# Hybrid layer: mLSTM heads plus biased attention, gated merge and output norm

A Trainium2 kernel in Tile, and a series of changes to it. Each change is traced through the code, then its result is given.

The kernel first records every instruction as an `Op` in a `Recorder`, whose `depend` derives dependencies from overlapping boxes of each buffer. `issue` then simulates the five engines and the slot counts per tag for several reserves, and `run` replays the fastest order inside `tc.manual_schedule()`. The recorded work normalises the input, projects 16 chunks through a convolution into gates and scores, runs four mLSTM heads, then sixteen attention heads in pairs, and merges both through gates into an output projection with residual and norm. Most matrix products use float32r high and low parts, accumulated in PSUM banks of the tags `mm` and `x`. Working tiles share slots by tag: 51 for `u`, and 4 each for `w1280`, `w1408`, `raw`, `whi` and `wlo`.

## The inputs

The reference program's inputs, by name, type and shape:

~~~text
x: float32 [1, 512, 1024]
norm_in_g: float32 [1, 1024]
w_in: float32 [1, 1024, 12288]
gate_b: float32 [1, 2048]
conv_w: float32 [1, 4, 2048]
conv_b: float32 [1, 2048]
wq_m: float32 [1, 512, 4, 4]
wk_m: float32 [1, 512, 4, 4]
wv_m: float32 [1, 512, 4, 4]
w_if: float32 [1, 6144, 8]
b_if: float32 [1, 8]
head_norm_g: float32 [1, 2048]
skip_m: float32 [1, 2048]
w_pa: float32 [1, 1024, 1024]
w_pb: float32 [1, 2048, 1024]
w_out: float32 [1, 1024, 1024]
rel_bias: float32 [32, 16]
norm_out_g: float32 [1024]
~~~

## The kernel

This version passes the check below.

~~~python
import heapq
import math
from contextlib import ExitStack
import numpy as np
import concourse.bass as bass
import concourse.tile as tile
from concourse import mybir
from concourse._compat import with_exitstack
F32 = mybir.dt.float32
F32R = mybir.dt.float32r
I32 = mybir.dt.int32
AF = mybir.ActivationFunctionType
OP = mybir.AluOpType
P = 128
T = 512
NT = T // P
D = 1024
NK = D // P
MW = 2048
NMT = MW // P
HEADS_A = 16
HEADS_M = 4
EPS = 1e-6
NEG = -1.0e30
BIG = 1.0e30
CQ, CK, CV, CZA, CXM, CZM, COM, CG = 0, 8, 16, 24, 32, 48, 64, 80
PC_NG, PC_CW, PC_CB, PC_HG, PC_SK, PC_GB, PC_N = 0, 8, 72, 88, 104, 120, 136
class Buf:
    def __init__(self, make, tag, row, psum=False):
        self.make, self.tag, self.row, self.psum = make, tag, row, psum
        self.real, self.left, self.log = None, 0, []
    def get(self):
        if self.real is None:
            self.real = self.make()
        return self.real
class View:
    def __init__(self, buf, shadow, chain=()):
        self.buf, self.shadow, self.chain = buf, shadow, chain
    def then(self, f):
        return View(self.buf, f(self.shadow), self.chain + (f,))
    def get(self):
        x = self.buf.get()
        for f in self.chain:
            x = f(x)
        return x
    def __getitem__(self, key):
        return self.then(lambda x: x[key])
    def rearrange(self, *a, **k):
        return self.then(lambda x: x.rearrange(*a, **k))
    def to_broadcast(self, s):
        return self.then(lambda x: x.to_broadcast(s))
    def bitcast(self, d):
        return self.then(lambda x: x.bitcast(d))
    @property
    def cols(self):
        return math.prod(self.shadow.shape[1:])
    def box(self):
        ap = self.shadow.ap
        if self.buf.psum:
            return 0, 1, 0, 1
        if self.buf.row is None:
            o = self.shadow.offset
            return 0, 1, o, o + 1 + sum(s * (n - 1) for s, n in ap)
        p, f = divmod(self.shadow.offset, self.buf.row)
        return p, p + ap[0][1], f, f + 1 + sum(s * (n - 1) for s, n in ap[1:])
class Op:
    def __init__(self, eng, fn, args, kw, prio):
        self.eng, self.fn, self.args, self.kw, self.prio = eng, fn, args, kw, prio
        self.need, self.users, self.allocs = {}, [], []
        self.ready = 0.0
    def __lt__(self, other):
        return id(self) < id(other)
class Recorder:
    ENGINES = ("tensor", "vector", "scalar", "gpsimd", "sync")
    def __init__(self, nc, base):
        self.nc, self.base, self.ops = nc, base, []
        self.caps, self.order = {}, {}
        self.ahead = 0
    def engine(self, name):
        rec = self
        class Proxy:
            def __getattr__(self, fn):
                return lambda *a, **k: rec.add(name, fn, a, k)
        return Proxy()
    def buf(self, make, shape, dt, tag=None, cap=1, psum=False, dram=False):
        steps, s = [], 1
        for n in reversed(shape):
            steps.insert(0, [s, n])
            s *= n
        shadow = bass.AP(tensor=self.base, offset=0, ap=steps)
        if dt != F32:
            shadow = shadow.bitcast(dt)
        if tag is not None:
            self.caps[tag] = cap
        return View(Buf(make, tag, None if dram else s // shape[0], psum), shadow)
    def add(self, eng, fn, args, kw):
        op = Op(eng, fn, args, kw, len(self.ops) - self.ahead)
        ins = [x for x in (*args[1:], *(v for k, v in kw.items() if k != "accum_out")) if isinstance(x, View)]
        outs = [x for x in (args[0], kw.get("accum_out")) if isinstance(x, View)]
        for v in ins:
            self.depend(op, v, False)
        for v in outs:
            self.depend(op, v, True)
        op.bufs = list(dict.fromkeys(v.buf for v in (*ins, *outs)))
        for b in op.bufs:
            b.left += 1
        op.cost, op.after = self.cost(op, ins, outs)
        self.ops.append(op)
    def depend(self, op, v, write):
        b, (p0, p1, f0, f1) = v.buf, v.box()
        if not b.log and b.tag is not None:
            assert write
            op.allocs.append(b)
            self.order.setdefault(b.tag, []).append(b)
            b.first = op
        elif b.tag is not None and b.first is not op:
            op.need[b.first] = True
        keep = []
        for e in b.log:
            o, w, q0, q1, g0, g1 = e
            if o is not op and (w or write) and p0 < q1 and q0 < p1 and f0 < g1 and g0 < f1:
                op.need[o] = True
                if write and p0 <= q0 and q1 <= p1 and f0 <= g0 and g1 <= f1:
                    continue
            keep.append(e)
        keep.append((op, write, p0, p1, f0, f1))
        b.log = keep
    @staticmethod
    def cost(op, ins, outs):
        if not outs:
            return 60, 100
        out, n = outs[0], outs[0].cols
        src = ins[0] if ins else out
        if op.fn == "dma_start":
            return 60, 0
        if op.eng == "tensor":
            if op.fn == "transpose":
                return 4 * 64 / 2.4 if n > 8 else 27, 250
            rate = 1 if src.shadow.dtype == F32R else 4
            if rate == 1 and n < 256:
                return 213, 250
            return max(rate * n / 2.4, 213 if rate == 4 else 0), 250
        if op.eng == "scalar":
            extra = sum(93 for k in ("scale", "bias") if isinstance(op.kw.get(k), View))
            extra += 93 if "accum_out" in op.kw else 0
            return 0.833 * n + (50 if src.buf.psum else 93) + extra, 140
        if op.eng == "gpsimd":
            return 2.0 * n + 40 if op.fn != "memset" else 0.9 * n + 30, 140
        fast = op.fn in ("tensor_scalar", "tensor_copy", "memset") and not src.buf.psum
        per = 0.52 if fast else 1.04
        if op.fn in ("bn_stats",):
            n = src.cols
        if op.fn == "reciprocal":
            per = 6.25
        if op.fn == "tensor_tensor_scan":
            per = 2.08
        return per * n + 68, 140
    def issue(self, reserve):
        todo = {}
        for op in self.ops:
            op.users, op.ready = [], 0.0
            todo[op] = len(op.need)
        for op in self.ops:
            for o in op.need:
                o.users.append(op)
        free = dict(self.caps)
        left = {b: b.left for op in self.ops for b in op.bufs}
        pending = {t: list(bs) for t, bs in self.order.items()}
        ready = {e: [] for e in self.ENGINES}
        idle = {e: 0.0 for e in self.ENGINES}
        link, hw = 0.0, 0.0
        events, seq, done = [], 0, []
        def at(t, kind, what):
            nonlocal seq
            seq += 1
            heapq.heappush(events, (t, seq, kind, what))
        def room(op):
            for b in op.allocs:
                earlier = pending[b.tag].index(b)
                if free[b.tag] < 1 + min(earlier, reserve.get(b.tag, 1 << 30)):
                    return False
            return True
        for op in self.ops:
            if not todo[op]:
                at(0.0, "ready", op)
        while events:
            now = events[0][0]
            while events and events[0][0] <= now:
                _, _, kind, what = heapq.heappop(events)
                if kind == "ready":
                    heapq.heappush(ready[what.eng], (what.prio, what))
                elif kind == "free":
                    free[what.tag] += 1
            for e in self.ENGINES:
                if idle[e] > now or not ready[e]:
                    continue
                blocked, op = [], None
                while ready[e]:
                    x = heapq.heappop(ready[e])
                    if room(x[1]):
                        op = x[1]
                        break
                    blocked.append(x)
                    if len(blocked) > 40:
                        break
                for x in blocked:
                    heapq.heappush(ready[e], x)
                if op is None:
                    continue
                for b in op.allocs:
                    free[b.tag] -= 1
                    pending[b.tag].remove(b)
                done.append(op)
                op.start = now
                end = now + op.cost
                idle[e] = end
                at(end, "idle", e)
                seen = end + op.after
                if e == "sync":
                    shape = next(x.shadow.shape for x in op.args if isinstance(x, View))
                    hw = max(hw, now) + 450
                    begin = max(link, hw + 650)
                    link = begin + max(math.prod(shape) * 4 / 359, 64)
                    seen = link + 900
                for u in op.users:
                    lag = 0 if e == u.eng == "tensor" else op.after
                    u.ready = max(u.ready, seen if e == "sync" else end + lag)
                    todo[u] -= 1
                    if not todo[u]:
                        at(max(u.ready, now), "ready", u)
                for b in op.bufs:
                    left[b] -= 1
                    if not left[b] and b.tag is not None:
                        at(seen, "free", b)
        if len(done) < len(self.ops):
            return None
        return max(idle.values()), done
    def run(self, reserves):
        best = None
        for r in reserves:
            got = self.issue(r)
            if got is not None and (best is None or got[0] < best[0]):
                best = got
        for op in best[1]:
            a = [x.get() if isinstance(x, View) else x for x in op.args]
            k = {n: x.get() if isinstance(x, View) else x for n, x in op.kw.items()}
            getattr(getattr(self.nc, op.eng), op.fn)(*a, **k)
        return best[0]
@with_exitstack
def hybrid_layer(ctx, tc, a, out):
    nc = tc.nc
    R = Recorder(nc, a["win"].tensor)
    V, A, PE, G, SP = (R.engine(e) for e in ("vector", "scalar", "tensor", "gpsimd", "sync"))
    cpool = ctx.enter_context(tc.tile_pool(name="const", bufs=1))
    upool = ctx.enter_context(tc.tile_pool(name="slots", bufs=1))
    wpool = ctx.enter_context(tc.tile_pool(name="weights", bufs=1))
    spool = ctx.enter_context(tc.tile_pool(name="small", bufs=1))
    dpool = ctx.enter_context(tc.tile_pool(name="dram", bufs=1, space=bass.MemoryType.DRAM))
    psum = ctx.enter_context(tc.tile_pool(name="psum", bufs=1, space=bass.MemoryType.PSUM))
    def tile_of(pool, shape, dt, name, tag, cap, psum=False):
        return R.buf(lambda: pool.tile(shape, dt, name=name, tag=tag, bufs=cap), shape, dt, tag, cap, psum)
    def slot(name, dt=F32):
        return tile_of(upool, [P, 516], dt, name, "u", NSLOT)
    def mm_bank(name):
        return tile_of(psum, [P, 512], F32, name, "mm", 2, True)
    def sc_bank(name):
        return tile_of(psum, [P, 512], F32, name, "x", 6, True)
    pv_bank = sc_bank
    def wide(name, dt=F32):
        return tile_of(upool, [P, 1280], dt, name, "w1280", NWIDE)
    def wide_t(name):
        return tile_of(upool, [P, 1408], F32R, name, "w1408", NWT)
    def small(name, n):
        return tile_of(spool, [P, 8], F32, name, "small", NSMALL)[:, :n]
    def const(name, shape, dt=F32):
        return R.buf(lambda: cpool.tile(shape, dt, name=name), shape, dt)
    def raw_chunk(name, p=P):
        return tile_of(wpool, [P, 1024], F32, name, "raw", NRAW)[:p]
    def dram(name, shape):
        return R.buf(lambda: dpool.tile(shape, F32, name=name), shape, F32, dram=True)
    def mm3(ps, lh, ll, rh, rl, first, last):
        PE.matmul(ps, lh, rh, start=first, stop=False)
        PE.matmul(ps, lh, rl, start=False, stop=False)
        PE.matmul(ps, ll, rh, start=False, stop=last)
    def rsqrt(v, n, name):
        y = small(name + "_y", n)
        t = small(name + "_t", n)
        V.tensor_scalar(y.bitcast(I32), v.bitcast(I32), -0.5, float(0x5F3759DF), op0=OP.mult, op1=OP.add)
        for _ in range(3):
            V.tensor_tensor(t, y, y, op=OP.mult)
            V.tensor_tensor(t, t, v, op=OP.mult)
            V.tensor_scalar(t, t, -0.5, 1.5, op0=OP.mult, op1=OP.add)
            V.tensor_tensor(y, y, t, op=OP.mult)
        return y
    xin = []
    for t in range(NT):
        xt = raw_chunk("xin")
        SP.dma_start(xt, a["x"][t * P:(t + 1) * P, :])
        xin.append(xt)
    ident = const("ident", [P, P], F32)
    SP.dma_start(ident, a["ident"])
    pc = const("pc", [P, PC_N], F32)
    SP.dma_start(pc, a["pc"])
    order = [a["win"][CXM + c] for c in range(NMT)]
    for h in range(HEADS_M):
        order += [a["win"][COM + 4 * h + c] for c in range(4)]
        order += [a["win"][CZM + 4 * h + c] for c in range(4)]
        order += [a["wpb"][h, c] for c in range(4)]
    for p in range(HEADS_A // 2):
        if p % 2 == 0:
            order += [a["win"][CV + p], a["win"][CV + p + 1]]
        order += [a["win"][c + p] for c in (CQ, CK, CZA)]
    for d in range(NK):
        order += [a["win"][CG + d], a["win"][CG + NK + d]]
    order += [a["wpa"][d] for d in range(NK)]
    ready = []
    used = [0]
    def load_weights():
        raw = raw_chunk("raw")
        SP.dma_start(raw, order[len(ready)])
        hi = tile_of(wpool, [P, 1024], F32R, "whi", "whi", NHL)
        lo = tile_of(wpool, [P, 1024], F32R, "wlo", "wlo", NHL)
        A.activation(hi, raw, AF.Copy)
        V.tensor_sub(lo, raw, hi.bitcast(F32))
        ready.append((hi, lo))
    def weights(ahead=NAHEAD):
        while len(ready) < min(len(order), used[0] + 1 + ahead):
            load_weights()
        used[0] += 1
        return ready[used[0] - 1]
    xs = []
    for t in range(NT):
        sq = tile_of(wpool, [P, 1024], F32, "sq", "whi", NHL)
        ss = small("ss", 1)
        A.activation(sq, xin[t], AF.Square, accum_out=ss)
        ms = small("ms", 1)
        V.tensor_scalar(ms, ss, 1.0 / D, EPS, op0=OP.mult, op1=OP.add)
        r = rsqrt(ms, 1, "rx")
        V.tensor_scalar(xin[t], xin[t], r, None, op0=OP.mult)
        xs.append(xin[t])
    xh, xl = [], []
    for k in range(NK):
        ps = sc_bank("xT")
        for t in range(NT):
            PE.transpose(ps[:, t * P:(t + 1) * P], xs[t][:, k * P:(k + 1) * P], ident)
        h = slot("xh", F32R)[:, :T]
        l = slot("xl", F32R)[:, :T]
        g = pc[:, PC_NG + k:PC_NG + k + 1]
        A.activation(h, ps, AF.Copy, scale=g)
        V.scalar_tensor_tensor(l, ps, g, h.bitcast(F32), op0=OP.mult, op1=OP.subtract)
        xh.append(h)
        xl.append(l)
    def proj_t(name):
        hi, lo = weights()
        ps = mm_bank(name)
        for k in range(NK):
            c = slice(k * P, (k + 1) * P)
            mm3(ps, hi[:, c], lo[:, c], xh[k], xl[k], k == 0, k == NK - 1)
        return ps
    def proj_n(name):
        hl = [weights(), weights(NAHEAD - 1)]
        for t in range(NT):
            ps = mm_bank(name)[:, :256]
            tt = slice(t * P, (t + 1) * P)
            for k in range(NK):
                hi, lo = hl[k // 4]
                c = slice((k % 4) * 256, (k % 4 + 1) * 256)
                mm3(ps, xh[k][:, tt], xl[k][:, tt], hi[:, c], lo[:, c], k == 0, k == NK - 1)
            yield t, ps
    half = const("half", [P, 96], F32)
    V.tensor_scalar(half[:, 0:80], pc[:, PC_CW:PC_CW + 80], 0.5, None, op0=OP.mult)
    hs = const("hs", [P, 48], F32)
    V.tensor_scalar(hs, pc[:, PC_HG:PC_HG + 48], 0.5, None, op0=OP.mult)
    cmask = const("cmask", [P, P], F32)
    SP.dma_start(cmask, a["cmask"])
    bif = const("bif", [4, 2], F32)
    SP.dma_start(bif, a["bif"])
    def conv_silu(xm, ct):
        c = slot("conv")[:, :T]
        w = lambda j: half[:, ct * 4 + j:ct * 4 + j + 1]
        V.tensor_scalar(c, xm[:, 0:T], w(0), half[:, 64 + ct:65 + ct], op0=OP.mult, op1=OP.add)
        for j in range(1, 4):
            V.scalar_tensor_tensor(c, xm[:, j:j + T], w(j), c, op0=OP.mult, op1=OP.add)
        th = slot("cth")[:, :T]
        A.activation(th, c, AF.Tanh)
        V.scalar_tensor_tensor(c, th, 1.0, c, op0=OP.add, op1=OP.mult)
        return c
    def split(src, name, n=T):
        h = slot(name + "h", F32R)[:, :n]
        l = slot(name + "l", F32R)[:, :n]
        A.activation(h, src, AF.Copy)
        V.tensor_sub(l, src, h.bitcast(F32))
        return h, l
    ust = [[slot("ust", F32R)[:, :512].rearrange("p (c m) -> p c m", c=4) for _ in range(4)] for _ in range(2)]
    def fold_gates():
        for m in range(2):
            for q in range(4):
                G.memset(ust[m][q].bitcast(F32), 0.0)
        wrep = []
        brow = slot("brow")[:, :192].rearrange("p (n c o) -> p n c o", n=3, o=4)
        SP.dma_start(brow, a["brow"])
        for n in range(3):
            w = slot("wrep")[:, :512].rearrange("p (c o g) -> p c o g", c=NMT, o=4)
            SP.dma_start(w, a["wrep"][n])
            V.tensor_mul(w, w, brow[:, n, :, :, None].to_broadcast([P, NMT, 4, 8]))
            wrep.append(w)
        for m, ns in ((0, (0, 1)), (1, (2,))):
            u = slot("usum")[:, :128].rearrange("p (c g) -> p c g", c=NMT)
            first = True
            for n in ns:
                for o in range(4):
                    if first:
                        V.tensor_copy(u, wrep[n][:, :, o, :])
                        first = False
                    else:
                        V.tensor_add(u, u, wrep[n][:, :, o, :])
            for q in range(4):
                for g in range(2):
                    src = u[:, 4 * q:4 * q + 4, 4 * g:4 * g + 4]
                    uh = ust[m][q][:, :, 32 * g:32 * g + 4]
                    V.tensor_copy(uh, src)
                    V.tensor_sub(ust[m][q][:, :, 64 + 32 * g:68 + 32 * g], src, uh.bitcast(F32))
    def block_mats(names, h):
        out_ = []
        for n in names:
            b = slot(n)[:, :512]
            SP.dma_start(b, a[n][h])
            out_.append(b)
        return out_
    def fold_qk(h):
        bq, bk = block_mats(("bqt", "bkt"), h)
        ps = sc_bank("M")
        for c in range(4):
            cc = slice(c * P, (c + 1) * P)
            PE.matmul(ps[:, cc], bk[:, cc], bq[:, cc], start=True, stop=True)
        Mh, Ml = slot("Mh", F32R)[:, :512], slot("Ml", F32R)[:, :512]
        sc = 512.0 ** -0.5
        A.activation(Mh, ps, AF.Copy, scale=sc)
        V.scalar_tensor_tensor(Ml, ps, sc, Mh.bitcast(F32), op0=OP.mult, op1=OP.subtract)
        return Mh, Ml
    xmd = dram("xmd", [NMT, P, T])
    sxd = dram("sxd", [NMT, P, T])
    gps = pv_bank("gates")
    sps = None
    sraw = []
    for ct in range(NMT):
        h, c = divmod(ct, 4)
        ps = proj_t("xm")
        if c == 0:
            Mh, Ml = fold_qk(h)
            sps = [sc_bank("S") for _ in range(3)]
        m = slot("xm")[:, :T + 3]
        G.memset(m[:, 0:3], 0.0)
        A.activation(m[:, 3:], ps, AF.Copy)
        SP.dma_start(xmd[ct], m[:, 3:])
        xc = conv_silu(m, ct)
        ch, cl = split(xc, "xc")
        s = slot("sx")[:, :T]
        V.tensor_scalar(s, xc, hs[:, 16 + ct:17 + ct], None, op0=OP.mult)
        SP.dma_start(sxd[ct], s)
        ps = sc_bank("kp")
        cc = slice(c * P, (c + 1) * P)
        mm3(ps, Mh[:, cc], Ml[:, cc], ch, cl, True, True)
        kh, kl = split(ps, "kp")
        mh, ml = split(m[:, 3:], "xm")
        if ct == 0:
            fold_gates()
        for i, (w, x) in enumerate(((1, mh), (1, ml), (0, ch), (0, cl))):
            PE.matmul(gps, ust[w][ct // 4][:, ct % 4, :], x, start=ct == 0 and i == 0,
                      stop=ct == NMT - 1 and i == 3)
        for j in range(NT):
            t0 = j * P
            q0 = min(t0, T - 256)
            b, o = ((0, 0), (1, 0), (2, 0), (2, 256))[j]
            ss = slice(t0, t0 + P)
            mm3(sps[b][:, o:o + T - q0], kh[:, ss], kl[:, ss], ch[:, q0:], cl[:, q0:], c == 0 and j < 3, c == 3 and j != 2)
        if c == 3:
            sr = wide("sraw")
            A.activation(sr[:, 0:512], sps[0], AF.Copy)
            A.activation(sr[:, 512:896], sps[1][:, :384], AF.Copy)
            A.activation(sr[:, 896:1152], sps[2][:, :256], AF.Copy)
            A.activation(sr[:, 1152:1280], sps[2][:, 384:], AF.Copy)
            sraw.append(sr)
    def row(name, dt=F32):
        return slot(name, dt)[:4, :T]
    s1, s2, li, f = row("s1"), row("s2"), row("li"), row("f")
    V.tensor_copy(s2, gps[96:100])
    V.tensor_add(f, gps[32:36], s2)
    V.tensor_scalar(f, f, bif[:, 1:2], None, op0=OP.add)
    V.tensor_copy(s1, gps[64:68])
    V.tensor_add(li, gps[0:4], s1)
    V.tensor_scalar(li, li, bif[:, 0:1], None, op0=OP.add)
    nab, ex, u1, lnu, d1, t1 = (row(n) for n in ("nab", "ex", "u1", "lnu", "d1", "t1"))
    V.scalar_tensor_tensor(nab, f, -1.0, f, op0=OP.mult, op1=OP.min)
    A.activation(ex, nab, AF.Exp)
    V.tensor_scalar(u1, ex, 1.0, None, op0=OP.add)
    A.activation(lnu, u1, AF.Ln)
    V.scalar_tensor_tensor(d1, u1, -1.0, ex, op0=OP.add, op1=OP.subtract)
    V.tensor_scalar(t1, ex, 0.5, -1.0, op0=OP.mult, op1=OP.add)
    V.tensor_mul(d1, d1, t1)
    V.tensor_add(lnu, lnu, d1)
    lf = row("lf")
    V.scalar_tensor_tensor(lf, f, 0.0, lnu, op0=OP.min, op1=OP.subtract)
    ones = row("ones")
    G.memset(ones, 1.0)
    bb, aa, AA, em = row("bb"), row("aa"), row("AA"), row("em")
    V.tensor_tensor_scan(bb, ones, lf, 0.0, op0=OP.mult, op1=OP.add)
    V.tensor_sub(aa, li, bb)
    V.tensor_tensor_scan(AA, aa, aa, 0.0, op0=OP.max, op1=OP.max)
    V.tensor_add(em, bb, AA)
    A.activation(em, em, AF.Exp, scale=-1.0)
    ps = sc_bank("aT")
    for t in range(NT):
        tt = slice(t * P, (t + 1) * P)
        PE.transpose(ps[:, 8 * t:8 * t + 4], aa[:, tt], ident[:4, :4])
        PE.transpose(ps[:, 8 * t + 4:8 * t + 8], em[:, tt], ident[:4, :4])
    aT = const("aT", [P, NT, 2, 4], F32)
    V.tensor_copy(aT.rearrange("p t w h -> p (t w h)"), ps[:, :32])
    Ah, Al = row("Ah", F32R), row("Al", F32R)
    A.activation(Ah, AA, AF.Copy)
    V.tensor_sub(Al, AA, Ah.bitcast(F32))
    selr = const("selr", [4, 4, P], F32)
    SP.dma_start(selr, a["sel"])
    sel = const("sel", [4, 4, P], F32R)
    V.tensor_copy(sel, selr)
    ym = [None] * NK
    def gate_o(h):
        th = [slot("tho")[:, :T] for _ in range(NT)]
        for c in range(2):
            for t, ps in proj_n("om"):
                A.activation(th[t][:, 256 * c:256 * c + 256], ps, AF.Tanh, scale=0.5)
        return th
    def silu2(ps, name):
        z = slot(name)[:, :T]
        A.activation(z, ps, AF.Tanh, scale=0.5)
        V.scalar_tensor_tensor(z, z, 1.0, ps, op0=OP.add, op1=OP.mult)
        return z
    def head(h):
        bv, = block_mats(("bv",), h)
        ps = sc_bank("Abc")
        PE.matmul(ps, sel[:, h, :], Ah, start=True, stop=False)
        PE.matmul(ps, sel[:, h, :], Al, start=False, stop=True)
        Abc = slot("Abc")[:, :T]
        A.activation(Abc, ps, AF.Copy)
        wh, wl = wide_t("Wh"), wide_t("Wl")
        sr = sraw[h]
        off = (0, 512, 896, 1152)
        for j in range(NT):
            t0 = j * P
            n = T - t0
            aj = aT[:, j, 0, h:h + 1]
            e = slot("E")[:, :n]
            V.scalar_tensor_tensor(e[:, :P], Abc[:, t0:t0 + P], aj, cmask, op0=OP.subtract, op1=OP.max)
            A.activation(e[:, :P], e[:, :P], AF.Exp, scale=-1.0)
            if n > P:
                A.activation(e[:, P:], Abc[:, t0 + P:], AF.Exp, scale=-1.0, bias=aj)
            oo = slice(off[j], off[j] + n)
            V.tensor_mul(e, sr[:, oo], e)
            A.activation(wh[:, oo], e, AF.Copy)
            V.tensor_sub(wl[:, oo], e, wh[:, oo].bitcast(F32))
        xm = []
        for c in range(4):
            x_ = slot("xmr")[:, :T]
            SP.dma_start(x_, xmd[4 * h + c])
            xm.append(x_)
        vh, vl = [], []
        for s in range(NT):
            ps = sc_bank("v")
            for c in range(4):
                cc = slice(c * P, (c + 1) * P)
                PE.matmul(ps[:, cc], xm[c][:, s * P:(s + 1) * P], bv[:, cc], start=True, stop=True)
            v1, v2 = slot("vh", F32R)[:, :514], slot("vl", F32R)[:, :514]
            G.memset(v1[:, 512:].bitcast(F32), 1.0)
            G.memset(v2[:, 512:].bitcast(F32), 0.0)
            A.activation(v1[:, :512], ps, AF.Copy)
            V.tensor_sub(v2[:, :512], ps, v1[:, :512].bitcast(F32))
            vh.append(v1)
            vl.append(v2)
        tho = gate_o(h)
        mv = small("mv", 8)
        rr = small("rr", 4)
        us = []
        for t in range(NT):
            pa = pv_bank("num")
            pb = pv_bank("num")
            for j in range(t + 1):
                tt = slice(off[j] + (t - j) * P, off[j] + (t - j + 1) * P)
                mm3(pa[:, :256], wh[:, tt], wl[:, tt], vh[j][:, :256], vl[j][:, :256], j == 0, j == t)
            for j in range(t + 1):
                tt = slice(off[j] + (t - j) * P, off[j] + (t - j + 1) * P)
                mm3(pb[:, :258], wh[:, tt], wl[:, tt], vh[j][:, 256:], vl[j][:, 256:], j == 0, j == t)
            u = tho[t]
            V.scalar_tensor_tensor(u[:, :256], tho[t][:, :256], 1.0, pa[:, :256], op0=OP.add, op1=OP.mult)
            V.scalar_tensor_tensor(u[:, 256:], tho[t][:, 256:], 1.0, pb[:, :256], op0=OP.add, op1=OP.mult)
            V.tensor_scalar(rr[:, t:t + 1], pb[:, 256:257], 2.0, None, op0=OP.mult)
            bs = small("bs", 6)
            V.bn_stats(bs, u)
            V.bn_aggr(mv[:, 2 * t:2 * t + 2], bs)
            us.append(u)
        V.scalar_tensor_tensor(rr, rr, -1.0, rr, op0=OP.mult, op1=OP.max)
        V.scalar_tensor_tensor(rr, aT[:, :, 1, h], 2.0, rr, op0=OP.mult, op1=OP.max)
        V.reciprocal(rr, rr)
        va = small("va", 4)
        V.tensor_mul(va, mv.rearrange("p (t w) -> p t w", w=2)[:, :, 1], rr)
        V.tensor_mul(va, va, rr)
        V.tensor_scalar(va, va, EPS, None, op0=OP.add)
        rs = rsqrt(va, 4, "rh")
        V.tensor_mul(rs, rs, rr)
        for t in range(NT):
            V.tensor_scalar(us[t], us[t], mv[:, 2 * t:2 * t + 1], rs[:, t:t + 1], op0=OP.subtract, op1=OP.mult)
        z = [silu2(proj_t("zm"), "zm") for c in range(4)]
        sx = []
        for c in range(4):
            x_ = slot("sxr")[:, :T]
            SP.dma_start(x_, sxd[4 * h + c])
            sx.append(x_)
        yh, yl = [], []
        for c in range(4):
            ct = 4 * h + c
            ps = sc_bank("hT")
            for t in range(NT):
                PE.transpose(ps[:, t * P:(t + 1) * P], us[t][:, c * P:(c + 1) * P], ident)
            V.scalar_tensor_tensor(sx[c], ps, hs[:, ct:ct + 1], sx[c], op0=OP.mult, op1=OP.add)
            V.tensor_mul(z[c], sx[c], z[c])
            h_, l_ = split(z[c], "y")
            yh.append(h_)
            yl.append(l_)
        for dp in range(4):
            hi, lo = weights()
            for dd in range(2):
                d = 2 * dp + dd
                ps = mm_bank("ym")
                for c in range(4):
                    cc = slice(c * 256 + dd * P, c * 256 + (dd + 1) * P)
                    mm3(ps, hi[:, cc], lo[:, cc], yh[c], yl[c], c == 0, c == 3)
                if h == 0:
                    ym[d] = slot("ymacc")[:, :T]
                    A.activation(ym[d], ps, AF.Copy)
                else:
                    V.tensor_add(ym[d], ym[d], ps)
    def rel_rows():
        onehot = raw_chunk("onehot", 32)[:, :640]
        SP.dma_start(onehot, a["onehot"])
        relb = const("relb", [32, HEADS_A], F32)
        SP.dma_start(relb, a["rel_bias"])
        lnm = raw_chunk("lnm", 16)[:, :640]
        SP.dma_start(lnm, a["lnmask"])
        frow = raw_chunk("frow", 16)[:, :640]
        for c0 in (0, 320):
            ps = sc_bank("frow")[:16, :320]
            PE.matmul(ps, relb, onehot[:, c0:c0 + 320], start=True, stop=True)
            V.tensor_add(frow[:, c0:c0 + 320], ps, lnm[:, c0:c0 + 320])
        fd = dram("fd", [16, 640])
        SP.dma_start(fd, frow)
        fr = dram("fr", [16, P, 640])
        SP.dma_start(fr, fd[:, None, :].to_broadcast([16, P, 640]))
        return fr
    for h in range(HEADS_M):
        head(h)
        if h == 0:
            fr = rel_rows()
    yaf = []
    vv = None
    for p in range(HEADS_A // 2):
        if p % 2 == 0:
            vv = []
            for t, ps in proj_n("va"):
                v = slot("va", F32R)[:, :512].rearrange("p (h w c) -> p h w c", h=4, w=2)
                src = ps.rearrange("p (h c) -> p h c", h=4)
                A.activation(v[:, :, 0, :], src, AF.Copy, scale=0.5)
                V.scalar_tensor_tensor(v[:, :, 1, :], src, 0.5, v[:, :, 0, :].bitcast(F32),
                                       op0=OP.mult, op1=OP.subtract)
                vv.append(v)
        qps = proj_t("qa")
        qh = [slot("qh", F32R)[:, :T] for _ in range(2)]
        ql = [slot("ql", F32R)[:, :T] for _ in range(2)]
        for w in range(2):
            src = qps[64 * w:64 * w + 64]
            for o in (0, 64):
                A.activation(qh[w][o:o + 64], src, AF.Copy, scale=0.125)
            for o in (0, 64):
                V.scalar_tensor_tensor(ql[w][o:o + 64], src, 0.125, qh[w][64 * w:64 * w + 64].bitcast(F32),
                                       op0=OP.mult, op1=OP.subtract)
        kps = proj_t("ka")
        kk = [slot("kk", F32R)[:, :T] for _ in range(2)]
        for w in range(2):
            src = kps[64 * w:64 * w + 64]
            o, o2 = 64 * w, 64 - 64 * w
            A.activation(kk[w][o:o + 64], src, AF.Copy)
            V.tensor_sub(kk[w][o2:o2 + 64], src, kk[w][o:o + 64].bitcast(F32))
        z = silu2(proj_t("za"), "za")
        ya = slot("ya")[:, :T]
        tmp = slot("yt")[:, :T]
        for w in range(2):
            hd = 2 * p + w
            tb = slot("tb")[:, :512]
            SP.dma_start(tb, fr[hd].then(lambda r: bass.AP(tensor=r.tensor, offset=r.offset + 127,
                                                           ap=[[639, P], [1, 512]])))
            pt = wide("p")
            pr = []
            for i in range(NT):
                n = P * (i + 1)
                N = max(n, 256)
                ps = sc_bank("sa")
                qq = slice(i * P, (i + 1) * P)
                PE.matmul(ps[:, :N], qh[w][:, qq], kk[w][:, :N], start=True, stop=False)
                PE.matmul(ps[:, :N], ql[w][:, qq], kk[w][:, :N], start=False, stop=True)
                s = pt[:, P * (i * (i + 1) // 2):][:, :n]
                mx, sm = small("mx", 1), small("sm", 1)
                V.tensor_tensor_reduce(s, ps[:, :n], tb[:, 512 - n:], op0=OP.add, op1=OP.min, scale=-1.0,
                                       scalar=3.0e38, accum_out=mx)
                A.activation(s, s, AF.Exp, scale=-1.0, bias=mx, accum_out=sm)
                V.reciprocal(sm, sm)
                V.tensor_scalar(s, s, sm, None, op0=OP.mult)
                pr.append(s)
            po = pv_bank("pv")
            pth, ptl = wide_t("pTh"), wide_t("pTl")
            off = (0, 512, 896, 1152)
            for j in range(NT):
                t0 = j * P
                q0 = min(t0, T - 256)
                ps = sc_bank("pT")
                for i in range(j, NT):
                    PE.transpose(ps[:, i * P:(i + 1) * P], pr[i][:, t0:t0 + P], ident)
                th, tl = pth[:, off[j]:off[j] + T - q0], ptl[:, off[j]:off[j] + T - q0]
                if q0 < t0:
                    G.memset(th[:, :t0 - q0].bitcast(F32), 0.0)
                    G.memset(tl[:, :t0 - q0].bitcast(F32), 0.0)
                A.activation(th[:, t0 - q0:], ps[:, t0:], AF.Copy)
                V.tensor_sub(tl[:, t0 - q0:], ps[:, t0:], th[:, t0 - q0:].bitcast(F32))
                lv = vv[j][:, 2 * (p % 2) + w].rearrange("p w c -> p (w c)")
                PE.matmul(po[:, q0:], lv, th, start=j == 0, stop=False)
                PE.matmul(po[:, q0:], lv, tl, start=False, stop=j == NT - 1)
            o, o2 = 64 * w, 64 - 64 * w
            A.activation(tmp[o:o + 64], po[o2:o2 + 64], AF.Copy)
            V.tensor_add(ya[o:o + 64], po[o:o + 64], tmp[o:o + 64])
        V.tensor_mul(ya, ya, z)
        yaf.append(ya)
    ga = []
    for d in range(NK):
        for g in range(2):
            ps = proj_t("gate")
            th = slot("thg")[:, :T]
            A.activation(th, ps, AF.Tanh, scale=0.5, bias=hs[:, 32 + 8 * g + d:33 + 8 * g + d])
            if g == 0:
                ga.append(th)
            else:
                V.scalar_tensor_tensor(ym[d], th, 1.0, ym[d], op0=OP.add, op1=OP.mult)
    go = const("go", [P, D], F32)
    SP.dma_start(go, a["norm_out_g"][None, :].to_broadcast([P, D]))
    mh, ml, woh, wol = [], [], [], []
    yah, yal = zip(*[split(y, "ya") for y in yaf])
    for d in range(NK):
        hi, lo = weights()
        ps = mm_bank("ya")
        for c in range(NK):
            cc = slice(c * P, (c + 1) * P)
            mm3(ps, hi[:, cc], lo[:, cc], yah[c], yal[c], c == 0, c == NK - 1)
        V.scalar_tensor_tensor(ga[d], ga[d], 1.0, ps, op0=OP.add, op1=OP.mult)
        V.tensor_add(ga[d], ga[d], ym[d])
        h_, l_ = split(ga[d], "mg")
        mh.append(h_)
        ml.append(l_)
    for d in range(NK):
        raw = raw_chunk("raw")
        SP.dma_start(raw, a["w_out"][d * P:(d + 1) * P, :])
        if d < 2:
            wl_ = wide("woh", F32R), wide("wol", F32R)
        elif d < 4:
            wl_ = wide_t("woh"), wide_t("wol")
        else:
            wl_ = None
        pieces = []
        for c in range(2):
            cc = slice(512 * c, 512 * c + 512)
            if wl_ is None:
                pieces.append(split(raw[:, cc], "wo"))
            else:
                A.activation(wl_[0][:, cc], raw[:, cc], AF.Copy)
                V.tensor_sub(wl_[1][:, cc], raw[:, cc], wl_[0][:, cc].bitcast(F32))
                pieces.append((wl_[0][:, cc], wl_[1][:, cc]))
        woh.append([x[0] for x in pieces])
        wol.append([x[1] for x in pieces])
    for t in range(NT):
        tt = slice(t * P, (t + 1) * P)
        xr = raw_chunk("xr")
        SP.dma_start(xr, a["x"][tt, :])
        sq = small("sq2", 2)
        for c in range(2):
            cc = slice(512 * c, 512 * c + 512)
            ps = mm_bank("out")
            for d in range(NK):
                mm3(ps, mh[d][:, tt], ml[d][:, tt], woh[d][c], wol[d][c], d == 0, d == NK - 1)
            V.scalar_tensor_tensor(xr[:, cc], ps, 0.5, xr[:, cc], op0=OP.mult, op1=OP.add)
            junk = slot("junk")[:, :T]
            A.activation(junk, xr[:, cc], AF.Square, accum_out=sq[:, c:c + 1])
        ms = small("mso", 1)
        V.tensor_add(ms, sq[:, 0:1], sq[:, 1:2])
        V.tensor_scalar(ms, ms, 1.0 / D, EPS, op0=OP.mult, op1=OP.add)
        r = rsqrt(ms, 1, "ro")
        for c in range(2):
            cc = slice(512 * c, 512 * c + 512)
            V.scalar_tensor_tensor(xr[:, cc], xr[:, cc], r, go[:, cc], op0=OP.mult, op1=OP.mult)
            SP.dma_start(out[tt, cc], xr[:, cc])
    with tc.manual_schedule():
        R.run([{"u": k, "mm": 0, "x": 2, "small": 8} for k in (0, 4, 8, 16, 64)])
NSMALL = 40
NSLOT = 51
NRAW = 4
NHL = 4
NAHEAD = 2
NWIDE = 4
NWT = 4
def _bucket(dist):
    with np.errstate(divide="ignore"):
        d = np.maximum(dist, 16).astype(np.float32) / np.float32(16)
        large = 16 + (np.log(d) / np.float32(math.log(2048 / 16)) * np.float32(16)).astype(np.int32)
    return np.where(dist < 16, dist, np.minimum(large, 31))
def _constants():
    j = np.arange(640)
    dist = 511 - j
    ok = (dist >= 0) & (j < 639)
    count = (ok & (dist <= 128)).astype(np.int64) + (ok & (dist % 4 == 0)) + (ok & (dist % 16 == 0))
    lnmask = np.where(count > 0, np.log(np.maximum(count, 1)), NEG).astype(np.float32)
    b = _bucket(np.clip(dist, 0, 511))
    onehot = (np.arange(32)[:, None] == b[None, :]).astype(np.float32)
    s, t = np.arange(P)[:, None], np.arange(P)[None, :]
    return {
        "onehot": onehot,
        "lnmask": np.ascontiguousarray(np.broadcast_to(lnmask, (16, 640))),
        "ident": np.eye(P, dtype=np.float32),
        "cmask": np.where(t < s, BIG, 0.0).astype(np.float32),
        "sel": np.ascontiguousarray(np.broadcast_to(np.eye(4, dtype=np.float32)[:, :, None], (4, 4, P))),
    }
def _layouts(i):
    def cols(v, n):
        return v.reshape(n, P).T
    w = i["w_in"][0]
    tform = w.reshape(NK, P, 96, P).transpose(2, 1, 0, 3).reshape(96, P, 1024)
    nform = w.reshape(2, 4, P, 48, 256).transpose(3, 0, 2, 1, 4).reshape(96, P, 1024)
    win = tform.copy()
    for c0, c1 in ((CV, CZA), (COM, CG)):
        win[c0:c1] = nform[c0:c1]
    pc = np.concatenate([
        cols(i["norm_in_g"][0], NK),
        i["conv_w"][0].reshape(4, NMT, P).transpose(2, 1, 0).reshape(P, 64),
        cols(i["conv_b"][0], NMT), cols(i["head_norm_g"][0], NMT), cols(i["skip_m"][0], NMT),
        cols(i["gate_b"][0], NMT)], axis=1)
    def blockdiag(m, transposed):
        o = np.zeros((NMT, 32, 4, 32, 4), m.dtype)
        m = m.reshape(NMT, 32, 4, 4)
        for g in range(32):
            o[:, g, :, g, :] = m[:, g].transpose(0, 2, 1) if transposed else m[:, g]
        return o.reshape(HEADS_M, 4, P, P).transpose(0, 2, 1, 3).reshape(HEADS_M, P, 512)
    mats = (i["wq_m"][0], i["wk_m"][0], i["wv_m"][0])
    brow = np.stack([m.reshape(NMT, P, 4).transpose(1, 0, 2) for m in mats], axis=1)
    wrep = np.repeat(i["w_if"][0].reshape(3, NMT, 32, 1, 32), 4, axis=3).reshape(3, NMT, P, 4, 8)
    wrep = wrep.transpose(0, 2, 1, 3, 4)
    return {
        "x": i["x"][0],
        "win": win,
        "wpb": i["w_pb"][0].reshape(4, 4, P, 4, 256).transpose(0, 3, 2, 1, 4).reshape(4, 4, P, 1024),
        "wpa": i["w_pa"][0].reshape(NK, P, NK, P).transpose(2, 1, 0, 3).reshape(NK, P, 1024),
        "w_out": i["w_out"][0],
        "pc": pc,
        "bqt": blockdiag(mats[0], True),
        "bkt": blockdiag(mats[1], True),
        "bv": blockdiag(mats[2], False),
        "brow": brow,
        "wrep": wrep,
        "bif": i["b_if"][0].reshape(2, 4).T,
        "rel_bias": i["rel_bias"],
        "norm_out_g": i["norm_out_g"],
    }
def kernel(**inputs):
    import concourse.bacc as _bacc
    from concourse.bass_utils import run_bass_kernel_spmd as _run
    host = {k: np.asarray(v) for k, v in inputs.items()}
    feeds = {**_layouts(host), **_constants()}
    nc = _bacc.Bacc("TRN2", target_bir_lowering=False, num_devices=1)
    arrays, aps = {}, {}
    for name, v in feeds.items():
        v = np.ascontiguousarray(v)
        arrays[f"in_{name}_dram"] = v
        aps[name] = nc.dram_tensor(f"in_{name}_dram", v.shape, mybir.dt.from_np(v.dtype), kind="ExternalInput").ap()
    out = nc.dram_tensor("out_0_dram", (T, D), F32, kind="ExternalOutput").ap()
    with tile.TileContext(nc) as tc:
        hybrid_layer(tc, aps, out)
    r = _run(nc, [arrays], core_ids=[0])
    return r.results[0]["out_0_dram"].reshape(1, T, D)
~~~

## The check

Each version is built for the chip and then run in the instruction-level simulator with its race detector on. The run must end, and the outputs must be finite and agree with the reference within bounds. A version can fail by a data race (a PSUM bank conflict among them), a semaphore race, a deadlock, NaN or inf, wrong values, a read of memory that it has not written, or a refusal by the build. The simulator fills memory that was never written with NaN and refuses most reads of bytes that still belong to an earlier tile. Tile gives a tile its slot at its first write; tiles of one tag take their slots in the order in which the code first writes them, while other ready work may be reordered; a deadlock over slots is found when the kernel is built.

## Change 1, to the kernel above

This one passes the check and is taken as given; a later change starts from it.

~~~diff
--- before.py
+++ after.py
@@ -803,7 +803,7 @@
             V.scalar_tensor_tensor(xr[:, cc], xr[:, cc], r, go[:, cc], op0=OP.mult, op1=OP.mult)
             SP.dma_start(out[tt, cc], xr[:, cc])
     with tc.manual_schedule():
-        R.run([{"u": k, "mm": 0, "x": 2, "small": 8} for k in (0, 4, 8, 16, 64)])
+        print("predicted", R.run([{"u": k, "mm": 0, "x": 2, "small": 8} for k in (0, 4, 8, 16, 64)]))
 NSMALL = 40
 NSLOT = 51
 NRAW = 4
~~~

## Change 2, on top of change 1

This one passes the check and is taken as given; later changes start from it.

~~~diff
--- before.py
+++ after.py
@@ -66,10 +66,8 @@
 class Op:
     def __init__(self, eng, fn, args, kw, prio):
         self.eng, self.fn, self.args, self.kw, self.prio = eng, fn, args, kw, prio
-        self.need, self.users, self.allocs = {}, [], []
+        self.need, self.users, self.allocs = set(), [], []
         self.ready = 0.0
-    def __lt__(self, other):
-        return id(self) < id(other)
 class Recorder:
     ENGINES = ("tensor", "vector", "scalar", "gpsimd", "sync")
     def __init__(self, nc, base):
@@ -101,7 +99,7 @@
             self.depend(op, v, False)
         for v in outs:
             self.depend(op, v, True)
-        op.bufs = list(dict.fromkeys(v.buf for v in (*ins, *outs)))
+        op.bufs = {v.buf for v in (*ins, *outs)}
         for b in op.bufs:
             b.left += 1
         op.cost, op.after = self.cost(op, ins, outs)
@@ -114,12 +112,12 @@
             self.order.setdefault(b.tag, []).append(b)
             b.first = op
         elif b.tag is not None and b.first is not op:
-            op.need[b.first] = True
+            op.need.add(b.first)
         keep = []
         for e in b.log:
             o, w, q0, q1, g0, g1 = e
             if o is not op and (w or write) and p0 < q1 and q0 < p1 and f0 < g1 and g0 < f1:
-                op.need[o] = True
+                op.need.add(o)
                 if write and p0 <= q0 and q1 <= p1 and f0 <= g0 and g1 <= f1:
                     continue
             keep.append(e)
@@ -188,7 +186,7 @@
             while events and events[0][0] <= now:
                 _, _, kind, what = heapq.heappop(events)
                 if kind == "ready":
-                    heapq.heappush(ready[what.eng], (what.prio, what))
+                    heapq.heappush(ready[what.eng], (what.prio, id(what), what))
                 elif kind == "free":
                     free[what.tag] += 1
             for e in self.ENGINES:
@@ -197,8 +195,8 @@
                 blocked, op = [], None
                 while ready[e]:
                     x = heapq.heappop(ready[e])
-                    if room(x[1]):
-                        op = x[1]
+                    if room(x[2]):
+                        op = x[2]
                         break
                     blocked.append(x)
                     if len(blocked) > 40:
~~~

## Change 3, on top of change 2

~~~diff
--- before.py
+++ after.py
@@ -110,9 +110,6 @@
             assert write
             op.allocs.append(b)
             self.order.setdefault(b.tag, []).append(b)
-            b.first = op
-        elif b.tag is not None and b.first is not op:
-            op.need.add(b.first)
         keep = []
         for e in b.log:
             o, w, q0, q1, g0, g1 = e
@@ -239,7 +236,9 @@
             got = self.issue(r)
             if got is not None and (best is None or got[0] < best[0]):
                 best = got
-        for op in best[1]:
+        for n,op in enumerate(best[1]):
+            for b in op.allocs:
+                if b.tag=='w1408': print(n,op.start,op.fn,op.prio,b.tag)
             a = [x.get() if isinstance(x, View) else x for x in op.args]
             k = {n: x.get() if isinstance(x, View) else x for n, x in op.kw.items()}
             getattr(getattr(self.nc, op.eng), op.fn)(*a, **k)
~~~

The change removes the dependency of each later access on a buffer's first recorded writer, `b.first`, and prints the `w1408` allocations during replay. Two things are to be checked: whether no op touching a disjoint part of a buffer can issue before the op whose `allocs` claims its slot in `room`, and whether each tile's first write in the replayed order finds a slot whose earlier tile is finished.

For `pTh` the op with `allocs` is the `j == 0` activation on columns 0 to 511. At `j == 3`, `t0` is 384 and `q0` 256, so `G.memset(th[:, :t0 - q0].bitcast(F32), 0.0)` writes columns 1152 to 1279, which no earlier entry overlaps. Its `need` and `allocs` are both empty: it is ready at 0.0 and `room` returns True. On gpsimd 57 memsets precede these (16 `xm`, 8 `ust`, 1 `ones`, 32 value), and the scan gives up after 41 blocked ones. With 17 issued it reaches them.

Head 0's `Wh` comes later: it needs `aT`, hence all 24 `xm` and `ust` memsets. In the replay, the memsets of the first two attention heads' `pTh` and `pTl` take all 4 `w1408` slots, and the third head's `pTh` waits. Those four end with the `po` matmuls, which need `qa` weights. In `order` those stand behind 48 head weights through 4 `whi` slots. Head 0's `wpb` weights free theirs after matmuls that read `yh`, which needs `Wh`, and `Wh` needs a `w1408` slot. None is left, so the circle closes.

Verdict: it deadlocks.

Result: the version deadlocked.

~~~text
DeadlockException: Deadlock detected!
Tile pTh_939 (needed by I-940, InstMemset from kernel.py::244) is waiting for a slot of tag 'w1408' of pool 'slots' (bufs=4); all of that tag's slots are held by pTh_925, pTh_931, pTl_928, pTl_936.
If the tiles on a line above must be live at the same time, raise bufs= for their tag or give some of them another tag.
  line 884, in kernel: with tile.TileContext(nc) as tc:
~~~

## Change 4, on top of change 2

~~~diff
--- before.py
+++ after.py
@@ -292,13 +292,13 @@
         return y
     xin = []
     for t in range(NT):
-        xt = raw_chunk("xin")
-        SP.dma_start(xt, a["x"][t * P:(t + 1) * P, :])
+        xt = wpool.tile([P, D], F32, name="xin", tag="raw", bufs=NRAW)
+        nc.sync.dma_start(xt, a["x"][t * P:(t + 1) * P, :])
         xin.append(xt)
-    ident = const("ident", [P, P], F32)
-    SP.dma_start(ident, a["ident"])
-    pc = const("pc", [P, PC_N], F32)
-    SP.dma_start(pc, a["pc"])
+    ident = cpool.tile([P, P], F32, name="ident")
+    nc.scalar.dma_start(ident, a["ident"])
+    pc = cpool.tile([P, PC_N], F32, name="pc")
+    nc.scalar.dma_start(pc, a["pc"])
     order = [a["win"][CXM + c] for c in range(NMT)]
     for h in range(HEADS_M):
         order += [a["win"][COM + 4 * h + c] for c in range(4)]
@@ -314,10 +314,10 @@
     ready = []
     used = [0]
     def load_weights():
-        raw = raw_chunk("raw")
-        SP.dma_start(raw, order[len(ready)])
-        hi = tile_of(wpool, [P, 1024], F32R, "whi", "whi", NHL)
-        lo = tile_of(wpool, [P, 1024], F32R, "wlo", "wlo", NHL)
+        raw = wpool.tile([P, 1024], F32, name="raw", tag="raw", bufs=NRAW)
+        nc.sync.dma_start(raw, order[len(ready)])
+        hi = wpool.tile([P, 1024], F32R, name="whi", tag="whi", bufs=NHL)
+        lo = wpool.tile([P, 1024], F32R, name="wlo", tag="wlo", bufs=NHL)
         A.activation(hi, raw, AF.Copy)
         V.tensor_sub(lo, raw, hi.bitcast(F32))
         ready.append((hi, lo))
@@ -328,7 +328,7 @@
         return ready[used[0] - 1]
     xs = []
     for t in range(NT):
-        sq = tile_of(wpool, [P, 1024], F32, "sq", "whi", NHL)
+        sq = wpool.tile([P, 1024], F32, name="sq", tag="whi", bufs=NHL)
         ss = small("ss", 1)
         A.activation(sq, xin[t], AF.Square, accum_out=ss)
         ms = small("ms", 1)
@@ -365,14 +365,14 @@
                 c = slice((k % 4) * 256, (k % 4 + 1) * 256)
                 mm3(ps, xh[k][:, tt], xl[k][:, tt], hi[:, c], lo[:, c], k == 0, k == NK - 1)
             yield t, ps
-    half = const("half", [P, 96], F32)
+    half = cpool.tile([P, 96], F32, name="half")
     V.tensor_scalar(half[:, 0:80], pc[:, PC_CW:PC_CW + 80], 0.5, None, op0=OP.mult)
-    hs = const("hs", [P, 48], F32)
+    hs = cpool.tile([P, 48], F32, name="hs")
     V.tensor_scalar(hs, pc[:, PC_HG:PC_HG + 48], 0.5, None, op0=OP.mult)
-    cmask = const("cmask", [P, P], F32)
-    SP.dma_start(cmask, a["cmask"])
-    bif = const("bif", [4, 2], F32)
-    SP.dma_start(bif, a["bif"])
+    cmask = cpool.tile([P, P], F32, name="cmask")
+    nc.scalar.dma_start(cmask, a["cmask"])
+    bif = cpool.tile([4, 2], F32, name="bif")
+    nc.scalar.dma_start(bif, a["bif"])
     def conv_silu(xm, ct):
         c = slot("conv")[:, :T]
         w = lambda j: half[:, ct * 4 + j:ct * 4 + j + 1]
~~~

The change allocates the input, weight and several constant tiles directly from the pools and issues their loads at once through `nc.sync` and `nc.scalar`, outside the `Recorder`. Two things are to be checked: whether recorded ops on `hi`, `lo`, `xin` and `half` still replay after the writes they need, and whether each reuse of a `raw` slot by an immediate load follows the emitted readers of its earlier tile.

Recorded ops on plain tiles have no `View`, so `add` sees no dependency. `V.tensor_sub(lo, raw, hi.bitcast(F32))` gets an empty `need` and is ready at 0.0. `V.tensor_scalar(xin[t], xin[t], r, None, op0=OP.mult)` must wait for `r`, after the Square, `ms` and 13 `rsqrt` ops. The vector engine, idle meanwhile, takes the first `lo` subtraction ahead of the scaling.

`NRAW` is 4, and the four `xin` loads fill tag `raw`. The first weight load is emitted while recording, when no reader of `xin` has been emitted. It waits for an `xin` slot. That slot is released after the scaling of `xin`. The scaling stands behind the first `lo` subtraction in the replayed order, and `tc.manual_schedule()` keeps that order on VectorE. The subtraction waits for that weight load: 4 slots held, 0 free, and the circle is closed.

The subtraction also precedes the activation that writes `hi`. That fault needs running instructions; the slot circle already stops the build.

Verdict: it deadlocks.

Result: the version deadlocked.

~~~text
DeadlockException: Deadlock detected!
Tile raw_94 (needed by I-95, InstDMACopy from kernel.py::318) is waiting for a slot of tag 'raw' (without tag= or offset=, a tile's tag is its name) of pool 'weights' (bufs=4); all of that tag's slots are held by xin_72, xin_74, xin_76, xin_78.
If the tiles on a line above must be live at the same time, raise bufs= for their tag or give some of them another tag.
  line 885, in kernel: with tile.TileContext(nc) as tc:
~~~

## Change 5, on top of change 2

~~~diff
--- before.py
+++ after.py
@@ -110,9 +110,6 @@
             assert write
             op.allocs.append(b)
             self.order.setdefault(b.tag, []).append(b)
-            b.first = op
-        elif b.tag is not None and b.first is not op:
-            op.need.add(b.first)
         keep = []
         for e in b.log:
             o, w, q0, q1, g0, g1 = e
~~~

The change removes `b.first` from `depend`, so that later accesses to a tagged buffer depend only on ops whose boxes overlap theirs. Two things are to be checked: whether the op carrying a buffer in `allocs` is still the first to write it in the issued order, and whether the `free` counts in `issue` match the slots that Tile hands out at first write for tags such as `w1408`, `w1280` and `u`.

The memset `G.memset(th[:, :t0 - q0].bitcast(F32), 0.0)` runs only at `j == 3`, on columns 1152 to 1279 of `pTh`. The op holding `pTh` in `allocs` is the `j == 0` activation, on columns 0 to 511. The boxes are disjoint, so the memset has an empty `need`, is ready at 0.0 and passes `room` freely. Of the 57 gpsimd memsets recorded ahead, 17 must go before the 41-entry scan reaches it. Head 0's `Wh` needs 25 of them through `aT`. The memset is therefore the first write of `pTh`, ahead of its claimer and of `Wh`.

`issue` lowers `free["w1408"]` only for `allocs`, so it still reads 4 while these memsets take real slots. `pTh` and `pTl` of attention heads 0 and 1 hold 4 of 4; head 2's `pTh` waits. The holders are released by their `po` matmuls, which need `qa` weights. These follow head 0's `wpb` weights through 4 `whi` slots. The `wpb` matmuls need `yh`, `yh` needs `Wh`, and `Wh` needs a `w1408` slot. Nothing in this ring can move.

Verdict: it deadlocks.

Result: the version deadlocked.

~~~text
DeadlockException: Deadlock detected!
Tile pTh_939 (needed by I-940, InstMemset from kernel.py::242) is waiting for a slot of tag 'w1408' of pool 'slots' (bufs=4); all of that tag's slots are held by pTh_925, pTh_931, pTl_928, pTl_936.
If the tiles on a line above must be live at the same time, raise bufs= for their tag or give some of them another tag.
  line 882, in kernel: with tile.TileContext(nc) as tc:
~~~
